# A change to a kernel

A Trainium2 kernel in Tile. Each change is traced through the code before it is run; then its result is given, and at the end why.

## The inputs

From the reference program:

~~~python
D_MODEL = 1024
BATCH = 1
SEQ = 512
DEPTH = 2
CHUNK = 64
Q_BLOCK = 128
N_MIXERS = 2
MEM_LEN = 256
MEM_WIDTH = D_MODEL // 4
MEM_HEADS = 4
MEM_HEAD_DIM = MEM_WIDTH // MEM_HEADS
TOKEN_WIDTH = D_MODEL - MEM_WIDTH
MIX_WIDTH = TOKEN_WIDTH + MEM_WIDTH
DIFF_HEAD_DIM = 64
DIFF_HEADS = TOKEN_WIDTH // (2 * DIFF_HEAD_DIM)
DIFF_PROJ = 3 * TOKEN_WIDTH + MEM_WIDTH
GLA_HEADS = 4
GLA_V_DIM = TOKEN_WIDTH // GLA_HEADS
GLA_K_DIM = GLA_V_DIM // 2
GLA_GATE_RANK = 16
GLA_GATE_TAU = 16.0
GLA_PROJ = 2 * GLA_HEADS * GLA_K_DIM + 2 * TOKEN_WIDTH + GLA_GATE_RANK + MEM_WIDTH
REL_BUCKETS = 32
REL_MAX_DIST = 128
D_FF = ((8 * D_MODEL // 3 + 127) // 128) * 128
CONV_WIDTH = 3
EPS = 1e-6
N_DIFF_LAYERS = (DEPTH + N_MIXERS - 1) // N_MIXERS
N_GLA_LAYERS = DEPTH // N_MIXERS
kernel_name = 'hybrid_diffattn_gla_memxattn_convffn'
_drawn_inputs = setup_inputs
def setup_inputs(seed: int = 0) -> dict:
    key = jax.random.key(seed)
    ks = jax.random.split(key, 21)
    f32 = jnp.float32
    def nrm(k, shape, scale):
        return jax.random.normal(k, shape, f32) * scale
    def gain(k, shape):
        return 1.0 + 0.05 * jax.random.normal(k, shape, f32)
    return {
        'x': nrm(ks[0], (BATCH, SEQ, D_MODEL), 1.0),
        'mem': nrm(ks[1], (BATCH, MEM_LEN, D_MODEL), 1.0),
        'rel_bias': nrm(ks[2], (REL_BUCKETS, DIFF_HEADS), 0.5),
        'attn_norm': gain(ks[3], (DEPTH, D_MODEL)),
        'ffn_norm': gain(ks[4], (DEPTH, D_MODEL)),
        'mem_norm': gain(ks[5], (DEPTH, D_MODEL)),
        'w_in_diff': nrm(ks[6], (N_DIFF_LAYERS, D_MODEL, DIFF_PROJ), D_MODEL ** -0.5),
        'diff_qk_norm': gain(ks[7], (N_DIFF_LAYERS, 2, DIFF_HEAD_DIM)),
        'diff_lambda': nrm(ks[8], (N_DIFF_LAYERS, 4, DIFF_HEAD_DIM), 0.1),
        'diff_out_norm': gain(ks[9], (N_DIFF_LAYERS, 2 * DIFF_HEAD_DIM)),
        'w_in_gla': nrm(ks[10], (N_GLA_LAYERS, D_MODEL, GLA_PROJ), D_MODEL ** -0.5),
        'gla_gate_w': nrm(ks[11], (N_GLA_LAYERS, GLA_GATE_RANK, GLA_HEADS * GLA_K_DIM), GLA_GATE_RANK ** -0.5),
        'gla_gate_b': nrm(ks[12], (N_GLA_LAYERS, GLA_HEADS * GLA_K_DIM), 0.1),
        'gla_out_norm': gain(ks[13], (N_GLA_LAYERS, GLA_V_DIM)),
        'w_mem_kv': nrm(ks[14], (DEPTH, D_MODEL, 2 * MEM_WIDTH), D_MODEL ** -0.5),
        'mem_qk_norm': gain(ks[15], (DEPTH, 2, MEM_HEAD_DIM)),
        'w_out': nrm(ks[16], (DEPTH, MIX_WIDTH, D_MODEL), MIX_WIDTH ** -0.5),
        'w_up': nrm(ks[17], (DEPTH, D_MODEL, 2 * D_FF), D_MODEL ** -0.5),
        'conv_w': nrm(ks[18], (DEPTH, CONV_WIDTH, 2 * D_FF), CONV_WIDTH ** -0.5),
        'conv_b': nrm(ks[19], (DEPTH, 2 * D_FF), 0.02),
        'w_down': nrm(ks[20], (DEPTH, D_FF, D_MODEL), D_FF ** -0.5),
    }
def setup_inputs(seed=0):
    import zlib
    import numpy as np
    out = dict(_drawn_inputs(seed))
    spreads = {}
    factors = {'mem_norm': 8.0,
     'gla_gate_b': 3.493,
     'gla_out_norm': 12.316,
     'mem_qk_norm': 8.0,
     'conv_b': 2.956}
    for name, (base, spread) in spreads.items():
        noise = np.random.default_rng([zlib.crc32(name.encode()), seed]).standard_normal(out[name].shape)
        drawn = base * np.exp(spread * noise) if base else spread * noise
        out[name] = __import__('jax').numpy.asarray(drawn.astype(out[name].dtype))
    for name, factor in factors.items():
        out[name] = (out[name] * factor).astype(out[name].dtype)
    return out
~~~

## The kernel

This version passes the check below. Parts that the changes do not touch are left out, as marked.

~~~python
import math
from bisect import bisect
from collections import deque
from contextlib import ExitStack
from itertools import cycle
import concourse.bass as bass
import concourse.tile as tile
from concourse import mybir
from concourse._compat import with_exitstack
F32 = mybir.dt.float32
F32R = mybir.dt.float32r
I32 = mybir.dt.int32
AF = mybir.ActivationFunctionType
ALU = mybir.AluOpType
AX = mybir.AxisListType
PSUM = bass.MemoryType.PSUM
DRAM = bass.MemoryType.DRAM
D = 1024
S = 512
KT = D // 128
NB = S // 128
MEM = 256
DFF = 2816
NJ = 2 * DFF // 128
EPS = 1e-6
LAM_INIT = 0.8 - 0.6 * math.exp(-0.3 * 0)
WTILE = 1024
HALVES = (6, 5)
XS = 36
WB = 6
STEPS, FILL = (8, 16), (4.65, 1.95, 1.8)
TOGETHER = (((0, 2), (0, 0)), ((0, 3),), ((0, 1), (1, 1)), ((1, 2), (1, 0)), ((1, 3),))
NT = 3 * len(TOGETHER)
PREPARE, FINISH = {4: 2, 6: 3, 9: 4, 11: 5}, {6: 0, 8: 1, 11: 2, 13: 3, 16: 4}
MLOGITS, MVALUES = {2: 0, 3: 1, 5: 2, 6: 3}, {5: 0, 8: 1}
K8 = tuple(range(KT))
C4 = tuple(range(4))
PASS = ([[(c, (0, 1, 6, 7, 2)) for c in C4], [(c, (3, 4, 5)) for c in C4]],
        [[(c, (0, 1, 2, 6, 7)) for c in (0, 1, 2)] + [(3, (0, 1, 2))],
         [(c, (3, 4, 5)) for c in (0, 1, 2)] + [(3, (6, 7, 3, 4, 5))]])
def _pieces():
    plan = []
    def piece(key, name, i, ks, *ranges):
        plan.append((key, name, i, ks, ranges))
    for l in range(2):
        if l == 0:
            w = "w_in_diff"
            piece(("qk", 0), w, 0, K8, (0, 256), (768, 1024))
            piece(("vm", 0), w, 0, K8, (1536, 1792), (2304, 2560))
            piece(("kv", 0), "w_mem_kv", 0, K8, (0, 512))
            piece(("qk", 1), w, 0, K8, (256, 512), (1024, 1280))
            piece(("v", 1), w, 0, K8, (1792, 2304))
            piece(("qk", 2), w, 0, K8, (512, 768), (1280, 1536))
            piece(("kv", 1), "w_mem_kv", 1, K8, (0, 512))
        else:
            w = "w_in_gla"
            piece(("gm", 1), w, 0, K8, (2304, 2576))
            for c in range(5):
                piece(("g", c), w, 0, K8, (512 * c, min(512 * c + 512, 2304)))
        for i, part in enumerate(PASS[l]):
            for c, ks in part:
                piece(("o", l, i, c), "w_out", l, ks, (256 * c, 256 * c + 256))
        base = 0
        for nq in HALVES:
            for q in range(base, base + nq):
                piece(("ua", l, q), "w_up", l, K8, (256 * q, 256 * q + 256))
                piece(("ug", l, q), "w_up", l, K8, (DFF + 256 * q, DFF + 256 * q + 256))
            for c in range(4):
                piece(("dn", l, base, c), "w_down", l, tuple(range(2 * base, 2 * base + 2 * nq)),
                      (256 * c, 256 * c + 256))
            base += nq
    return plan
def _blocks():
    out = []
    for key, name, i, ks, ranges in _pieces():
        w = sum(b - a for a, b in ranges)
        step = WTILE // w
        out.append([(name, i, ks[j:j + step], ranges, w) for j in range(0, len(ks), step)])
    return out
class Filler:
    def __init__(self):
        self.q = deque()
        self.credit = 0.0
    def add(self, cost, fn):
        self.q.append((cost, fn))
    def mark(self, name):
        self.q.append((0.0, name))
    def _pop(self):
        cost, fn = self.q.popleft()
        if isinstance(fn, str):
            return fn
        fn()
        self.credit -= cost
        return None
    def fill(self, us):
        self.credit = min(self.credit, 0.0) + us
        while self.q and (self.credit > 0 or isinstance(self.q[0][1], str)):
            self._pop()
    def need(self, name):
        if any(fn == name for _, fn in self.q):
            credit = self.credit
            while self._pop() != name:
                pass
            self.credit = credit
    def flush(self):
        while self.q:
            self._pop()
        self.credit = 0.0
@with_exitstack
def trunk(ctx, tc, head_d, x_t, mem_t, wpack, cols_a_d, cols_d, conv_d, gate_d, rel_bias, diff_lambda, consts, onehot, out):
    nc = tc.nc
    mm = nc.tensor.matmul
    V, A, G = nc.vector, nc.scalar, nc.gpsimd
    perm = ctx.enter_context(tc.tile_pool(name="perm", bufs=1))
    xs = ctx.enter_context(tc.tile_pool(name="xs", bufs=1))
    wp = ctx.enter_context(tc.tile_pool(name="wp", bufs=2))
    cp = ctx.enter_context(tc.tile_pool(name="cp", bufs=4))
    ps = ctx.enter_context(tc.tile_pool(name="ps", bufs=2, space=PSUM))
    dr = ctx.enter_context(tc.tile_pool(name="dr", bufs=1, space=DRAM))
    ctx.enter_context(tc.manual_schedule(engines={mybir.EngineType.PE}))
    def bank(tag):
        return ps.tile([128, 512], F32, name=f"ps_{tag}", tag=tag)
    def xtile():
        return xs.tile([128, S], F32, name="xt", tag="xs", bufs=XS)
    def split_tiles(pool=None, tag="xs", bufs=XS):
        pool = pool or xs
        return (pool.tile([128, S], F32R, name=tag + "h", tag=tag, bufs=bufs),
                pool.tile([128, S], F32R, name=tag + "l", tag=tag, bufs=bufs))
    def small(name, bufs=None):
        return cp.tile([128, 16], F32, name=name, tag=name, bufs=bufs)
    def blk(b, w=128):
        return slice(w * b, w * b + w)
    C = perm.tile([128, 512], F32, name="C")
    ident = C[:, 0:128]
    MP, MF = C[:, 128:256].bitcast(I32), C[:, 256:384].bitcast(I32)
    ones = C[:, 384:512]
    eps = perm.tile([128, 1], F32, name="eps")
    V.memset(eps, EPS)
    def transpose(dst, src):
        n = src.shape[0]
        nc.tensor.transpose(dst, src, ident[:n, :n])
    fed = {}
    def in_turn(ins, *behind):
        key = "A" if ins.ins.engine == mybir.EngineType.Activation else "V"
        if fed:
            for prev in (fed.get(key),) + behind:
                if prev is not None:
                    tc.add_manual_dep(ins.ins, prev.ins.name, mybir.DependencyInfo(
                        mybir.DependencyClass.NoSync, mybir.DependencyReason.DATA), reason="in turn")
            fed[key] = ins
        return ins
    def tables(name):
        tc.keep_in_program_order(A.preload_act_table_set(name))
    def newton(v, y, t):
        in_turn(V.tensor_mul(t, y, y))
        V.scalar_tensor_tensor(t, t, -0.5, v, op0=ALU.mult, op1=ALU.mult)
        V.scalar_tensor_tensor(y, t, 1.5, y, op0=ALU.add, op1=ALU.mult)
# ... lines 158 to 174 left out
    at = [0]
    def split_weights(c, raw, hi, lo, pin=()):
        ins = A.copy(hi[:, c], raw[:, c]), V.tensor_sub(lo[:, c], raw[:, c], hi[:, c].bitcast(F32))
        if fed:
            in_turn(ins[0], fed.get("exp"))
            in_turn(ins[1], fed.get("sum"))
        else:
            for i in pin:
                tc.keep_in_program_order(ins[i])
    def raw_tile():
        return wp.tile([128, WTILE], F32, name="raw", tag="raw", bufs=3)
    def load_raw(raw, n):
        nc.sync.dma_start(raw[:, :n], wpack[at[0], :, :n])
        at[0] += 1
        return raw
# ... lines 190 to 192 left out
    def ahead():
        while len(raw_q) < 3 and done[0] + len(raw_q) < len(order):
            _, n, w = order[done[0] + len(raw_q)]
            raw_q.append(load_raw(raw_tile(), n * w))
    def make_block(raws=None, pin=()):
# ... lines 198 to 206 left out
        hi, lo = (wp.tile([128, WTILE], F32R, name=t, tag=t, bufs=WB) for t in ("whi", "wlo"))
# ... lines 208 to 211 left out
    used = [0]
    def weights(key, by_block=False):
        i = used[0]
        assert plan[i][0] == key, (plan[i][0], key)
        limit = first_of[i] + WB if by_block else first_of[min(i + 2, len(plan))]
        while done[0] < min(max(limit, first_of[i + 1]), len(order)):
            make_block()
        used[0] += 1
        parts, made[i] = made[i], None
        return parts
    def freed(i, k):
        if k in [sum(len(b[2]) for b in blocks[i][:j + 1]) - 1 for j in range(len(blocks[i]))] and done[0] < len(order):
            make_block(pin=(0, 1))
    def split(hi, lo, src, gain, turn=False):
        ins = (A.activation(hi, src, AF.Copy, scale=gain),
               V.scalar_tensor_tensor(lo, src, gain, hi.bitcast(F32), op0=ALU.mult, op1=ALU.subtract))
        if turn:
            in_turn(ins[0])
            in_turn(ins[1])
    F = Filler()
    def gemm(sh, sl, nb, key, w, evac, hook=None):
        got, open_ = [], {}
        piece = [q[0] for q in plan].index(key)
        def unit(b, k0, k1):
            if not got:
                got.extend(weights(key, True))
            if k0 == 0:
                open_[b] = bank("mm")[:, :w]
            p = open_[b]
            for k in range(k0, k1):
                hi, lo = got[k]
                mm(p, sh[k][:, blk(b)], hi, start=k == 0, stop=False)
                mm(p, sh[k][:, blk(b)], lo, start=False, stop=False)
                mm(p, sl[k][:, blk(b)], hi, start=False, stop=k == KT - 1)
                if b == nb - 1:
                    freed(piece, k)
            if k1 == KT:
                if hook is not None and b == 0:
                    hook()
                evac(b, open_.pop(b))
        for b in range(nb):
            for k in range(0, KT, 2):
                F.add(6 * w / 2370.0, lambda b=b, k=k: unit(b, k, k + 2))
    def product(p, parts, n, pairs, ids=None):
        ids = range(len(parts)) if ids is None else ids
        first, last = (ids[0], ids[-1]) if len(ids) == len(parts) else (0, len(parts) - 1)
        for i in ids:
            (hi, lo), (bh, bl) = parts[i], pairs[i]
            mm(p, hi[:, blk(n)], bh, start=i == first, stop=False)
            mm(p, hi[:, blk(n)], bl, start=False, stop=False)
            mm(p, lo[:, blk(n)], bh, start=False, stop=i == last)
    xT = [None] * KT
    xh, xl = [None] * KT, [None] * KT
    xres = dr.tile([KT, 128, S], F32, name="xres")
    bias_d = dr.tile([6, 640], F32, name="bias_d")
    cols_a = perm.tile([128, 32], F32, name="cols_a")
    cols = perm.tile([128, 26], F32, name="cols")
    cv = [perm.tile([128, 4, NJ], F32, name=f"cv{l}") for l in range(2)]
    nlam = perm.tile([128, 1], F32, name="nlam")
    kmT = [None, perm.tile([128, 2, MEM], F32, name="kmT1")]
    vm = [None, perm.tile([128, 2, MEM], F32, name="vm1")]
    r_x = perm.tile([128, 3, 4], F32, name="r_x")
    r_mem = perm.tile([128, 2], F32, name="r_mem")
    def col(i, t=cols):
        return t[:, i:i + 1]
# ... lines 277 to 284 left out
    def group_norm(pool, y, nb, ng, d, on_dve=False):
        ss = small("ss")
        for b in range(0, nb, 2):
            sq = xtile()[:, :2 * ng * d]
            A.activation(sq, y[:, b:b + 2].rearrange("p b n -> p (b n)"), AF.Square)
            V.reduce_sum(ss[:, b * ng:(b + 2) * ng], sq.rearrange("p (g d) -> p g d", d=d), axis=AX.X)
        r = rsqrt(ss[:, :nb * ng], nb * ng, 1.0 / d, on_dve)
        yv = y.rearrange("p b (g d) -> p (b g) d", d=d)
        V.tensor_mul(yv, yv, r.unsqueeze(2).to_broadcast([128, nb * ng, d]))
    def bias_rows(rb, oh, bs):
        for c in (slice(0, 512), slice(512, 640)):
            n = c.stop - c.start
            p = bank("lg")
            mm(p[:6, :n], rb, oh[:, c], start=True, stop=True)
            V.tensor_copy(bs[c.start // 512], p[:6, :n])
    def lam(lv, lp):
        l2 = small("l2", 1)[:, :2]
        lv4 = lv.rearrange("p (a c b) -> p a c b", a=2, c=2)
        V.tensor_mul(lp, lv4[:, :, 0], lv4[:, :, 1])
        V.reduce_sum(l2, lp, axis=AX.X)
        A.activation(l2, l2, AF.Exp)
        V.scalar_tensor_tensor(nlam, l2[:, 1:2], -LAM_INIT, l2[:, 0:1], op0=ALU.add, op1=ALU.subtract)
    tables("natural_log_exp_and_others")
    memT = [xtile() for _ in range(4)]
    first = [bank("mm"), bank("mm"), bank("sm"), bank("sm")]
    def squares(src, acc):
        sq = xtile()
        A.activation(sq, src, AF.Square)
        if acc[0] is not None:
            V.tensor_add(sq, sq, acc[0])
        acc[0] = sq
    def token_rsqrt(tag, sq, nb, y, on_dve=False):
        p = bank(tag)
        for b in range(nb):
            mm(p[:, b:b + 1], sq[:, blk(b)], ones[:, 0:1], start=True, stop=True)
        return rsqrt(p[:, :nb], nb, 1.0 / D, on_dve, y=y)
    def small_vectors():
        for c in (c_dq, c_mq(0), c_mq(1)):
            V.tensor_scalar_mul(c, c, 0.125)
        V.tensor_scalar_mul(c_do, c_do, 1.0 - LAM_INIT)
        for t in range(3):
            V.tensor_scalar_mul(c_go(t), c_go(t), 0.5)
        lam(lv, xtile()[:, 0:128].rearrange("p (a b) -> p a b", a=2))
    E = mybir.EngineType
    load = nc.sync.dma_start
    with tc.tile_pool(name="ini", bufs=1) as ip, tc.manual_schedule(engines={E.Activation, E.DVE, E.Pool, E.SP}):
        idle = ip.tile([128, 512], F32, name="idle")
        rb = ip.tile([32, 6], F32, name="rb")
        oh = ip.tile([32, 640], F32, name="oh")
# ... lines 334 to 339 left out
        raws = [ip.tile([128, WTILE], F32, name=f"raw{i}") for i in range(4)]
        for t in (blk(0, S // 2), blk(1, S // 2)):
            A.dma_start(raws[0][:, t], wpack[0, :, t])
        head = ip.tile([128, 32 + S], F32, name="head")
# ... lines 344 to 351 left out
        at[0] = 4
# ... lines 353 to 358 left out
        parts, acc, split_w = [], [None], [None]
        made.append(parts)
        done[0] = 4
        def operands(k):
            if k % 2 == 0:
                split_w[0] = [wp.tile([128, WTILE], F32R, name=n, tag=n, bufs=WB) for n in ("whi", "wlo")]
            c = blk(k % 2, S)
            hi, lo = split_w[0]
            xh[k], xl[k] = split_tiles()
            if k == 0:
                for t in (blk(0, S // 2), blk(1, S // 2)):
                    V.tensor_copy(hi[:, t], raws[0][:, t])
                V.tensor_sub(lo[:, c], raws[0][:, c], hi[:, c].bitcast(F32))
                for t in (blk(0, S // 2), blk(1, S // 2)):
                    split(xh[0][:, t], xl[0][:, t], xT[0][:, t], col(0, head))
            else:
                split(xh[k], xl[k], xT[k], col(k, head))
                split_weights(c, raws[k // 2], hi, lo)
            parts.append((hi[:, c], lo[:, c]))
            squares(xT[k], acc)
        operands(0)
        for k in range(KT):
# ... lines 381 to 386 left out
            if k == KT - 2:
                for j in range(4):
                    if j == 3:
                        token_rsqrt("lg", acc[0], NB, r_x[:, 0])
                    make_block(second)
                weights(("qk", 0), True)
                small_vectors()
                for c in range(2):
                    load(bias_d[:, 512 * c:min(512 * c + 512, 640)], bs[c])
            hi, lo = parts[k]
            terms = (xh[k], hi), (xh[k], lo), (xl[k], hi)
            full, left, right = slice(0, S), blk(0, S // 2), blk(1, S // 2)
            todo = [(b, i, full) for b in range(NB) for i in range(3)]
            if k == 0:
                todo = [(0, 0, left), (1, 0, left), (0, 0, right), (1, 0, right)] + sorted(
                    [u for u in todo if u[:2] not in ((0, 0), (1, 0))], key=lambda u: u[1])
            for b, i, t in todo:
                xp, w = terms[i]
                mm(first[b][:, t], xp[:, blk(b)], w[:, t], start=k == 0 and i == 0 and t is not right,
                   stop=k == KT - 1 and i == 2)
    load(C[:, 0:384], consts[:, 0:384])
    for i in range(4):
        load(memT[i], mem_t[i])
    for l in range(2):
        load(cv[l].rearrange("p a b -> p (a b)"), conv_d[l])
    mem_acc = [None]
    def mem_squares():
        for i in range(4):
            squares(memT[i], mem_acc)
        sq = mem_acc[0]
        V.tensor_add(sq[:, 0:256], sq[:, 0:256], sq[:, 256:512])
    def mem_kv(l):
        hs, ls = [None] * KT, [None] * KT
        km = [None]
        def operands(ks=range(KT)):
            if l == 0:
                mem_squares()
            if km[0] is None:
                km[0] = xtile().rearrange("p (b n) -> p b n", b=2)
            for k in ks:
                if k % 2 == 0:
                    mh, ml = split_tiles()
                c = blk(k % 2, 256)
                hs[k], ls[k] = mh[:, c], ml[:, c]
                split(hs[k], ls[k], memT[k // 2][:, c], c_mem(l, k))
        def ev(b, p):
            in_turn(A.activation(km[0][:, b], p[:, :256], AF.Copy, scale=r_mem[:, b:b + 1]))
            in_turn(A.activation(vm[l][:, b], p[:, 256:], AF.Copy, scale=r_mem[:, b:b + 1]))
        def keys(tag="lg"):
            F.need(f"kv{l}")
            p = bank(tag)
            for hp in range(2):
                for b in range(2):
                    transpose(p[:, 256 * hp + 128 * b:256 * hp + 128 * b + 128], km[0][:, b, blk(hp)])
            in_turn(A.activation(kmT[l].rearrange("p a b -> p (a b)"), p, AF.Copy, scale=c_mk(l)))
        gemm(hs, ls, 2, ("kv", l), 512, ev,
             (lambda: token_rsqrt("lg", mem_acc[0], 2, r_mem)) if l == 0 else None)
        F.add(0.0, lambda: group_norm(None, km[0], 2, 4, 64))
        F.mark(f"kv{l}")
        return operands, keys
    class MemAttn:
        def __init__(self, pool, l, qm, mix, on_dve):
            self.pool, self.l, self.qm, self.mix, self.on_dve = pool, l, qm, mix, on_dve
            self.live = {}
        def norm(self):
            group_norm(self.pool, self.qm, NB, 4, 64, self.on_dve)
        def queries(self):
            self.qT = [xtile() for _ in range(2)]
            for hp in range(2):
                p = bank("tp")
                for b in range(NB):
                    transpose(p[:, blk(b)], self.qm[:, b, blk(hp)])
                in_turn(A.activation(self.qT[hp], p, AF.Copy, scale=c_mq(self.l)))
        def logits(self, *blocks):
            banks = [(bank(tag), bank(tag)) for _, tag in zip(blocks, ("lg", "sm"))]
            for b, pl in zip(blocks, banks):
                for hp in range(2):
                    for j in range(2):
                        hh = blk(j, 64)
                        mm(pl[j][:, blk(hp, 256)], self.qT[hp][hh, blk(b)], kmT[self.l][hh, hp], start=True, stop=True)
            for b, pl in zip(blocks, banks):
                self.softmax(b, pl)
        def softmax(self, b, pl):
            sm, rc = small("smm")[:, :4], small("rcm")[:, :4]
            for j in range(2):
                nm = small("nmm")
                in_turn(V.tensor_reduce(nm[:, :2], pl[j].rearrange("p (a b) -> p a b", a=2), axis=AX.X, op=ALU.max,
                                        negate=True))
                pe = xtile()
                for hp in range(2):
                    A.activation(pe[:, blk(hp, 256)], pl[j][:, blk(hp, 256)], AF.Exp, bias=nm[:, hp:hp + 1],
                                 accum_out=sm[:, 2 * j + hp:2 * j + hp + 1])
                V.reciprocal(rc[:, blk(j, 2)], sm[:, blk(j, 2)])
                pv = pe.rearrange("p (a b) -> p a b", a=2)
                V.tensor_mul(pv, pv, rc[:, blk(j, 2)].unsqueeze(2).to_broadcast([128, 2, 256]))
                self.live[2 * b + j] = pe
        def turn(self, u):
            pe = self.live[u]
            pt = bank("tp")
            for t in range(4):
                transpose(pt[:, blk(t)], pe[:, blk(t)])
            pT = xtile()
            in_turn((V.tensor_copy if self.l or u % 2 == 0 else A.copy)(pT, pt))
            self.live[u] = pT
        def values(self, pair):
            if pair == 0:
                for hp in range(2):
                    self.mix[6 + hp] = split_tiles() if self.l else split_tiles(self.pool, "mx", 4)
            po = bank("sm")
            for b in range(2):
                pT = [self.live.pop(2 * (2 * pair + b) + j) for j in range(2)]
                for hp in range(2):
                    for kb in range(2):
                        for j in range(2):
                            mm(po[blk(j, 64), blk(2 * hp + b)], vm[self.l][:, kb, blk(2 * hp + j, 64)],
                               pT[j][:, blk(2 * hp + kb)], start=kb == 0, stop=kb == 1)
            for hp in range(2):
                mh, ml = self.mix[6 + hp]
                split(mh[:, blk(pair, 256)], ml[:, blk(pair, 256)], po[:, blk(hp, 256)], 1.0, True)
    def diff_layer(pool, mix, acc):
        r = r_x[:, 0]
        qm = pool.tile([128, NB, MEM], F32, name="qm", bufs=1)
        kmT[0] = pool.tile([128, 2, MEM], F32, name="kmT0", bufs=1)
        vm[0] = pool.tile([128, 2, MEM], F32, name="vm0", bufs=1)
        v0 = pool.tile([128, NB, 256], F32, name="v0", bufs=1)
        v12 = pool.tile([128, NB, 512], F32, name="v12", bufs=1)
        vs = [v0, v12[:, :, 0:256], v12[:, :, 256:512]]
        qk = {}
        def halves(d0, d1):
            def ev(b, p):
                in_turn(A.activation(d0[:, b], p[:, :256], AF.Copy, scale=r[:, b:b + 1]))
                in_turn(A.activation(d1[:, b], p[:, 256:], AF.Copy, scale=r[:, b:b + 1]))
            return ev
        def project_qk(pr):
            qk[pr] = (pool.tile([128, NB, 256], F32, name="qs", bufs=1),
                      pool.tile([128, NB, 256], F32, name="ks", bufs=1))
            gemm(xh, xl, NB, ("qk", pr), 512, halves(*qk[pr]))
            F.mark(f"qk{pr}")
        heads, pairs, scales = {}, {}, []
        def norms(pr, i):
            F.need(f"qk{pr}")
            group_norm(pool, qk[pr][i], NB, 4, 64)
        def prepare(h):
            pr, j = divmod(h, 2)
            t2 = []
            for src, g, nm in zip(qk[pr], (c_dq, c_dk), ("qT", "kT")):
                dst = pool.tile([128, S], F32, name=nm, bufs=3)
                p = bank("tp")
                for b in range(NB):
                    transpose(p[:, blk(b)], src[:, b, blk(j)])
                in_turn(A.activation(dst, p, AF.Copy, scale=g))
                t2.append(dst)
            if j == 0:
                pairs[pr] = dict(s2=small("smd").rearrange("p (m b) -> p m b", b=8), nm=small("nmd"), rc=small("rcd"))
            heads[h] = dict(q=t2[0], k=t2[1], v=vs[pr], j=j, left=NB)
        live = {}
        def members(t):
            pr, s = divmod(t, len(TOGETHER))
            out, at = [], 0
            for j, i in TOGETHER[s]:
                out.append((2 * pr + j, i, 4 * j + i, at))
                at += 128 * (i + 1)
            return pr, out, at
        def bias(h):
            bt = heads[h]["bt"] = pool.tile([128, S], F32, name="bt", bufs=2)
            src = bass.AP(tensor=bias_d.tensor, offset=bias_d[h].offset + 1, ap=[[1, 128], [1, 512]])
            nc.sync.dma_start(bt, src)
            G.memset(bt[0:64, 0:64], -1e30)
        def logits(t):
            pr, group, _ = members(t)
            P = pairs[pr]
            s2, nm, rc = P["s2"], P["nm"], P["rc"]
            for h, _, _, _ in group:
                if "bt" not in heads[h]:
                    bias(h)
            pls = bank("lg"), bank("lg")
            for h, i, _, at in group:
                nk = 128 * (i + 1)
                cuts = (0, nk) if i == 0 else (0, nk // 2, nk)
                for k0, k1 in zip(cuts, cuts[1:]):
                    for m in range(2):
                        hh = blk(m, 64)
                        mm(pls[m][:, at + k0:at + k1], heads[h]["q"][hh, blk(i)], heads[h]["k"][hh, k0:k1],
                           start=True, stop=True)
            e = xtile(), xtile()
            for m in range(2):
                for h, i, g, at in group:
                    c = slice(at, at + 128 * (i + 1))
                    n1 = nm[:, 8 * m + g:8 * m + g + 1]
                    in_turn(V.tensor_tensor_reduce(
                        out=e[m][:, c], in0=pls[m][:, c], in1=heads[h]["bt"][:, 127 + 128 * i::-1], scale=-1.0,
                        scalar=1e38, op0=ALU.add, op1=ALU.min, accum_out=n1))
                    fed["exp"] = A.activation(e[m][:, c], e[m][:, c], AF.Exp, scale=-1.0, bias=n1,
                                              accum_out=s2[:, m, g:g + 1])
            ids = sorted(g for _, _, g, _ in group)
            step = max(ids[-1] - ids[0], 1)
            b, lr = slice(ids[0], ids[-1] + 1, step), slice(8 + ids[0], 9 + ids[-1], step)
            V.reciprocal(rc[:, b], s2[:, 1, b])
            V.scalar_tensor_tensor(rc[:, lr], rc[:, b], nlam, s2[:, 0, b], op0=ALU.mult, op1=ALU.mult)
            for _, i, g, at in group:
                c = slice(at, at + 128 * (i + 1))
                fed["sum"] = V.scalar_tensor_tensor(e[1][:, c], e[1][:, c], rc[:, 8 + g:9 + g], e[0][:, c],
                                                    op0=ALU.mult, op1=ALU.add)
            live[t] = e[1]
        def turn(t):
            _, _, n = members(t)
            pt = bank("tp")
            for c in range(0, n, 128):
                transpose(pt[:, c:c + 128], live[t][:, c:c + 128])
            wT = xtile()
            in_turn(A.copy(wT[:, :n], pt[:, :n]))
            live[t] = wT
        def values(t):
            pr, group, _ = members(t)
            wT = live.pop(t)
            for h, i, _, at in group:
                H = heads[h]
                if "po" not in H:
                    F.need(f"v{pr}")
                    H["po"] = bank("sm")
                for kb in range(i + 1):
                    mm(H["po"][:, blk(i)], wT[:, at + 128 * kb:at + 128 * kb + 128], H["v"][:, kb, blk(H["j"])],
                       start=kb == 0, stop=kb == i)
                H["left"] -= 1
                if H["left"] == 0:
                    output(h, pairs[pr]["s2"][:, 0, 4 * H["j"]:4 * H["j"] + NB])
        def output(h, s0):
            po = heads[h]["po"]
            rs, ss, sq = small("rs0")[:, :NB], small("ss")[:, :NB], xtile()
            V.reciprocal(rs, s0)
            for b in range(NB):
                in_turn(A.activation(sq[:, blk(b)], po[:, blk(b)], AF.Square, scale=rs[:, b:b + 1],
                                     accum_out=ss[:, b:b + 1]))
            y, close = rsqrt(ss, NB, 1.0 / 128, later=True)
            def scale():
                close()
                V.tensor_mul(rs, rs, y)
                o = heads[h]["o"] = pool.tile([128, NB, 128], F32, name="o", bufs=2)
                in_turn(V.tensor_mul(o, po.rearrange("p (b d) -> p b d", d=128),
                                     rs.unsqueeze(2).to_broadcast([128, NB, 128])))
            scales.append(scale)
        def finish(h):
            p = bank("tp")
            for b in range(NB):
                transpose(p[:, blk(b)], heads[h]["o"][:, b])
            mh, ml = split_tiles()
            split(mh, ml, p, c_do, True)
            mix[h] = (mh, ml)
        qk[0] = (pool.tile([128, NB, 256], F32, name="qs", bufs=1),
                 pool.tile([128, NB, 256], F32, name="ks", bufs=1))
        ev = halves(*qk[0])
        for b in range(NB):
            ev(b, first[b])
        norms(0, 0)
        norms(0, 1)
        gemm(xh, xl, NB, ("vm", 0), 512, halves(v0, qm))
        F.mark("v0")
        ops0, keys0 = mem_kv(0)
        F.fill(12.0)
        prepare(0)
        F.fill(2.5)
        prepare(1)
        ops0()
        F.fill(5.0)
        ma = MemAttn(pool, 0, qm, mix, False)
        fed["on"] = None
        for t in range(NT + 3):
            if t == 0:
                project_qk(1)
                gemm(xh, xl, NB, ("v", 1), 512, lambda b, p: in_turn(A.activation(
                    v12[:, b], p, AF.Copy, scale=r[:, b:b + 1])))
                F.mark("v1")
                project_qk(2)
            if t == 4:
                ops1, keys1 = mem_kv(1)
            if 4 <= t < 8:
                ops1((2 * t - 8, 2 * t - 7))
            if t == 2:
                keys0("tp")
            if t == 14:
                keys1("tp")
            if t == 10:
                load_x(x_t)
                out_proj(0, mix, 0, None)
            if t == 16:
                rest = out_proj(0, mix, 1, acc, 5)
            f = FILL[bisect(STEPS, t)]
            new = t == 5
            if t in PREPARE and t > 4:
                prepare(PREPARE[t])
            if t < NT and not new:
                logits(t)
            if t in FINISH:
                finish(FINISH[t])
            if 0 <= t - 2 < NT:
                values(t - 2)
            if t < NT and new:
                logits(t)
            F.fill(f)
            if 0 <= t - 1 < NT:
                turn(t - 1)
            while scales:
                scales.pop()()
            if t - 1 in MLOGITS:
                ma.turn(2 * MLOGITS[t - 1])
            if t in MVALUES:
                ma.values(MVALUES[t])
            if t in MLOGITS:
                ma.logits(MLOGITS[t])
            if t == NT + 2:
                F.flush()
            if t == 0:
                F.need("v0")
                ma.norm()
            F.fill(f / 2)
            if t == 4:
                prepare(PREPARE[t])
            if t in (3, 7):
                norms((t + 1) // 4, 0)
                norms((t + 1) // 4, 1)
            F.fill(f / 2)
            if t - 1 in MLOGITS:
                ma.turn(2 * MLOGITS[t - 1] + 1)
            if t == 1:
                ma.queries()
            if t == NT + 2:
                finish(5)
        fed.clear()
        rest()
        F.flush()
    def gla_layer(pool, mix, acc):
        r = r_x[:, 2]
        qm = pool.tile([128, NB, MEM], F32, name="qm", bufs=1)
        q = pool.tile([128, NB, 384], F32, name="q", bufs=1)
        k = pool.tile([128, NB, 384], F32, name="k", bufs=1)
        v = pool.tile([128, NB, 768], F32, name="gv", bufs=1)
        rr = pool.tile([128, NB, 768], F32, name="rr", bufs=1)
        gl = pool.tile([128, NB, 16], F32, name="gl", bufs=1)
        gl3, gw3 = split_tiles()
        gl3, gw3 = gl3[:96], gw3[:96, :384]
        rq, rh = small("rq", 2), small("rh", 1)
        def scales():
            token_rsqrt("sm", acc[0], NB, r_x[:, 2], True)
            V.tensor_scalar_mul(rq[:, :NB], r, 96.0 ** -0.5)
            V.tensor_scalar_mul(rh[:, :NB], r, 0.5)
        def copy(dst, src, b, sc=r):
            A.activation(dst, src, AF.Copy, scale=sc[:, b:b + 1])
        def ev_gl(b, p):
            copy(gl[:, b], p[:, :16], b)
            copy(qm[:, b], p[:, 16:], b)
        def ev_r(b, p, off, w):
            th = xtile()[:, :w]
            d = rr[:, b, off:off + w]
            A.activation(th, p, AF.Tanh, scale=rh[:, b:b + 1])
            copy(d, p, b)
            V.scalar_tensor_tensor(d, th, 1.0, d, op0=ALU.add, op1=ALU.mult)
        def ev0(b, p):
            copy(q[:, b], p[:, :384], b, rq)
            copy(k[:, b, :128], p[:, 384:], b)
        def ev1(b, p):
            copy(k[:, b, 128:], p[:, :256], b)
            copy(v[:, b, :256], p[:, 256:], b)
        gemm(xh, xl, NB, ("gm", 1), 272, ev_gl, scales)
        F.flush()
        gemm(xh, xl, NB, ("g", 0), 512, ev0)
        gemm(xh, xl, NB, ("g", 1), 512, ev1)
        F.mark("qk")
        gemm(xh, xl, NB, ("g", 2), 512, lambda b, p: copy(v[:, b, 256:], p, b))
        F.mark("v")
        gemm(xh, xl, NB, ("g", 3), 512, lambda b, p: ev_r(b, p, 0, 512))
        F.mark("r0")
        gemm(xh, xl, NB, ("g", 4), 256, lambda b, p: ev_r(b, p, 512, 256))
        F.mark("r1")
        ma = MemAttn(pool, 1, qm, mix, True)
        G.memset(gl3.bitcast(F32), 1.0)
        G.memset(gl3[32:64].bitcast(F32), 0.0)
# ... lines 763 to 767 left out
        V.tensor_sub(gw3[64:96], gw[64:96], gw3[64:96].bitcast(F32))
        F.fill(1.0)
        p = bank("tp")
        for b in range(NB):
            transpose(p[:16, blk(b)], gl[:, b])
# ... lines 773 to 781 left out
        for h in range(4):
# ... lines 783 to 789 left out
            sums.append(pool.tile([96, S], F32, name=f"gs{h}", bufs=1))
# ... lines 791 to 826 left out
        def products(h):
# ... lines 828 to 834 left out
            x = qx[h] = pool.tile([96, NB, 192], F32, name="qx", bufs=2)
# ... lines 836 to 842 left out
        def scores(h):
            pp = bank("lg")
            for b in range(NB):
                mm(pp[:, blk(b)], ke[:, blk(b)], qi[:, blk(b)], start=True, stop=True)
            V.copy_predicated(sv, MF.unsqueeze(1).to_broadcast([128, NB, 128]),
                              pp.rearrange("p (b n) -> p b n", b=NB))
        def past_scores(h, b2):
            pp = bank("lg")
            for b in (2 * b2, 2 * b2 + 1):
                mm(pp[:, blk(b % 2, 192)], ki[:, blk(b)], qx[h][:, b], start=True, stop=True)
            pv = pp[:, :384].rearrange("p (b c n) -> p b c n", b=2, c=3)
            V.copy_predicated(
                sv[:, 2 * b2:2 * b2 + 2].rearrange("p b (c n) -> p b c n", c=2),
                MP.rearrange("p (c n) -> p c n", c=2).unsqueeze(1).to_broadcast([128, 2, 2, 64]), pv[:, :, 0:3:2])
            A.copy(sv[0:64, 2 * b2:2 * b2 + 2, 64:128], pv[0:64, :, 1])
        def turn_keys(h):
            pt = bank("tp")
            for b in range(3):
                transpose(pt[:, blk(b, 96)], ed[:, blk(b)])
            kd[h] = pool.tile([128, 3, 96], F32, name="kd", bufs=1)
            A.copy(kd[h].rearrange("p b d -> p (b d)"), pt[:, :288])
        state = {}
        def states(h, b2):
# ... lines 866 to 871 left out
            for b in bs:
                sl = p[:96, blk(b % 2, 192)]
                sn = pool.tile([96, 192], F32, name="st", bufs=4)
# ... lines 875 to 879 left out
        def outputs(h, b2):
            hv = blk(h, 192)
            if b2 == 0:
                o_[h] = pool.tile([128, NB, 192], F32, name="go", bufs=2)
            po = bank("sm")
            for b in (2 * b2, 2 * b2 + 1):
                oc = blk(b % 2, 192)
                mm(po[:, oc], s[:, blk(b)], v[:, b, hv], start=True, stop=b == 0)
                if b:
                    mm(po[:, oc], qx[h][:, b, 0:128], state[b - 1], start=False, stop=True)
            A.copy(o_[h][:, 2 * b2:2 * b2 + 2].rearrange("p b d -> p (b d)"), po[:, :384])
        def gate(pair):
            F.need(f"r{pair}")
            for h in (2 * pair, 2 * pair + 1):
                V.tensor_mul(rr[:, :, blk(h, 192)], rr[:, :, blk(h, 192)], o_[h])
        def finish(pair):
            for t in range(3 * pair, 3 * pair + 3):
                p = bank("tp")
                for b in range(NB):
                    transpose(p[:, blk(b)], rr[:, b, blk(t)])
                mh, ml = split_tiles()
                split(mh, ml, p, c_go(t % 3))
                mix[t] = (mh, ml)
                F.fill(1.2)
        decays(0)
        F.need("qk")
        F.fill(2.5)
        products(0)
        F.fill(2.5)
        f = 3.6
        for h in range(4):
            scores(h)
            past_scores(h, 0)
            F.fill(f)
            past_scores(h, 1)
            turn_keys(h)
            if h < 3:
                decays(h + 1)
            F.fill(f)
            states(h, 0)
            states(h, 1)
            if h < 3:
                products(h + 1)
            F.fill(f)
            if h == 2:
                gate(0)
            outputs(h, 0)
            outputs(h, 1)
            group_norm(pool, o_[h], NB, 1, 192, True)
            F.fill(f)
            if h == 2:
                finish(0)
                load_x(xres)
                out_proj(1, mix, 0, None)
        gate(1)
        F.fill(5.6)
        finish(1)
        F.flush()
    def load_x(src):
        for k in range(KT):
            xT[k] = xtile()
            nc.sync.dma_start(xT[k], src[k])
    def update(n, p, gain, acc):
        in_turn(V.tensor_add(xT[n], xT[n], p))
        if gain is None:
            return
        xh[n], xl[n] = split_tiles()
        split(xh[n], xl[n], xT[n], gain(n))
        squares(xT[n], acc)
    def out_proj(l, mix, part, acc, late=None):
        got, kk = {}, dict(PASS[l][part])
        turns = cycle(("mm", "mm", "sm", "sm") if late is not None else ("mm", "sm") if acc else ("mm",))
        def unit(n, i):
            c, ks = n // 2, kk[n // 2]
            if i == 0:
                if c not in got:
                    got[c] = weights(("o", l, part, c))
                got["p", n] = bank(next(turns))
            p = got["p", n]
            product(p, got[c], n % 2, [mix[k] for k in ks], (i,))
            if i == len(ks) - 1:
                update(n, p, None if acc is None else (lambda k: c_ffn(l, k)), acc)
        def give(units):
            for u in units:
                F.add(0.65, lambda u=u: unit(*u))
        units = [(2 * c + n, i) for c, ks in PASS[l][part] for n in range(2) for i in range(len(ks))]
        if (l, part) == (0, 0):
            units[:10] = sorted(units[:10], key=lambda u: u[1] // 2)
        if late is None:
            return give(units)
        early = [u for u in units if u[0] < 4 and kk[u[0] // 2][u[1]] != late]
        give([u for u in early if u[0] < 3])
        return lambda: give([u for u in early if u[0] == 3] + [u for u in units if u not in early])
    def ffn(pool, l, acc):
        rB = pool.tile([128, S], F32, name="rB", bufs=1)
        us = [pool.tile([128, S + 128], F32, name=f"u{i}", bufs=1)[:, :S + 2] for i in range(4)]
        for u in us:
            G.memset(u[:, 0:2], 0.0)
        nu = [0]
        def up(parts, n):
            i = nu[0]
            nu[0] += 1
            p = bank("mm" if i % 4 < 2 else "sm")
            product(p, parts, n, list(zip(xh, xl)))
            return p, us[i % 4]
        def conv(p, u, j):
            V.tensor_mul(u[:, 2:], p, rB)
            c = pool.tile([128, S], F32, name="cvo", bufs=6)
            A.activation(c, u[:, 2:], AF.Identity, scale=cv[l][:, 2, j:j + 1], bias=cv[l][:, 3, j:j + 1])
            V.scalar_tensor_tensor(c, u[:, 1:S + 1], cv[l][:, 1, j:j + 1], c, op0=ALU.mult, op1=ALU.add)
            V.scalar_tensor_tensor(c, u[:, 0:S], cv[l][:, 0, j:j + 1], c, op0=ALU.mult, op1=ALU.add)
            return c
        def row_scales(sq):
            p = bank("tp")
            mm(p, ones, sq, start=True, stop=True)
            v, t = xtile(), xtile()
            A.activation(rB, p, AF.Ln, scale=1.0 / D, bias=eps)
            V.tensor_scalar(v, p, 1.0 / D, EPS, op0=ALU.mult, op1=ALU.add)
            A.activation(rB, rB, AF.Exp, scale=-0.5)
            newton(v, rB, t)
        base = 0
        for half, nq in enumerate(HALVES):
            mids = []
            for q in range(base, base + nq):
                wa = weights(("ua", l, q))
                wg = None
                for n in range(2):
                    ua = up(wa, n)
                    wg = wg or weights(("ug", l, q))
                    if q == 0 and n == 0:
                        row_scales(acc[0])
                    ug = up(wg, n)
                    ca = conv(*ua, 2 * q + n)
                    cg = conv(*ug, 22 + 2 * q + n)
                    A.activation(cg, cg, AF.Silu)
                    V.tensor_mul(ca, ca, cg)
                    mh, ml = split_tiles() if len(mids) < 5 else split_tiles(pool, "mid", 18)
                    A.copy(mh, ca)
                    V.tensor_sub(ml, ca, mh.bitcast(F32))
                    mids.append((mh, ml))
            last = half == 1
            if last and l == 0:
                tables("natural_log_exp_and_others")
            acc2 = [None]
            for c in range(4):
                pn = bank("lg"), bank("tp")
                parts = weights(("dn", l, base, c))
                for n in range(2):
                    product(pn[n], parts, n, mids)
                for n in range(2):
                    if last and l == 1 and c == 3 and n == 1:
                        for t, queue in ((blk(0, S // 2), nc.sync), (blk(1, S // 2), nc.scalar)):
                            V.tensor_add(xT[7][:, t], xT[7][:, t], pn[n][:, t])
# ... lines 1033 to 1041 left out
    acc = None
    for l in range(2):
        with tc.tile_pool(name=f"at{l}", bufs=2) as pool:
# ... lines 1045 to 1052 left out
        with tc.tile_pool(name=f"ff{l}", bufs=2) as pool:
# ... lines 1054 to 1057 left out
    same = (i[:, None] // 64) == (i[None, :] // 64)
# ... lines 1059 to 1070 left out
def kernel(**inputs):
# ... lines 1072 to 1079 left out
    def wide(a, n):
        return a.reshape(n, 128).T
    blocks = [b for piece in _blocks() for b in piece]
    wpack = np.zeros((len(blocks), 128, WTILE), np.float32)
    for i, (name, l, ks, ranges, w) in enumerate(blocks):
# ... lines 1085 to 1107 left out
    for name, a in layouts.items():
        a = np.ascontiguousarray(a)
        arrays[f"in_{name}_dram"] = a
        args.append(nc.dram_tensor(f"in_{name}_dram", a.shape, mybir.dt.from_np(a.dtype),
                                   kind="ExternalInput").ap())
    args.append(nc.dram_tensor("out_0_dram", (KT, 128, S), F32, kind="ExternalOutput").ap())
# ... lines 1114 to 1118 left out
~~~

## The check

Each version is built for the chip and then run in the instruction-level simulator with its race detector on. The run must end, and the outputs must be finite and agree with the reference within bounds. A version can fail by a data race, a semaphore race, a deadlock, NaN or inf, wrong values, a read of memory that it has not written, or a refusal by the build. The simulator fills memory that was never written with NaN and refuses most reads of bytes that still belong to an earlier tile. Tile gives a tile its slot at its first write; tiles of one tag take their slots in the order in which the code first writes them, while other ready work may be reordered; a deadlock over slots is found when the kernel is built.

## Change 1, to the kernel above

~~~diff
--- before.py
+++ after.py
@@ -28,14 +28,14 @@
 HALVES = (6, 5)
 XS = 36
 WB = 6
-STEPS, FILL = (8, 16), (4.65, 1.95, 1.8)
+STEPS, FILL = (8, 11, 16), (3.25, 3.4, 2.1, 2.2)
 TOGETHER = (((0, 2), (0, 0)), ((0, 3),), ((0, 1), (1, 1)), ((1, 2), (1, 0)), ((1, 3),))
 NT = 3 * len(TOGETHER)
-PREPARE, FINISH = {4: 2, 6: 3, 9: 4, 11: 5}, {6: 0, 8: 1, 11: 2, 13: 3, 16: 4}
-MLOGITS, MVALUES = {2: 0, 3: 1, 5: 2, 6: 3}, {5: 0, 8: 1}
+PREPARE, FINISH = {4: 2, 5: 3, 9: 4, 11: 5}, {6: 0, 8: 1, 11: 2, 13: 3, 16: 4}
+MLOGITS, MVALUES = {13: 0, 14: 1, 15: 2, 16: 3}, {16: 0}
 K8 = tuple(range(KT))
 C4 = tuple(range(4))
-PASS = ([[(c, (0, 1, 6, 7, 2)) for c in C4], [(c, (3, 4, 5)) for c in C4]],
+PASS = ([[(c, (0, 1, 2)) for c in C4], [(c, (3, 4, 6, 7, 5)) for c in C4]],
         [[(c, (0, 1, 2, 6, 7)) for c in (0, 1, 2)] + [(3, (0, 1, 2))],
          [(c, (3, 4, 5)) for c in (0, 1, 2)] + [(3, (6, 7, 3, 4, 5))]])
 def _pieces():
@@ -46,11 +46,11 @@
         if l == 0:
             w = "w_in_diff"
             piece(("qk", 0), w, 0, K8, (0, 256), (768, 1024))
-            piece(("vm", 0), w, 0, K8, (1536, 1792), (2304, 2560))
+            piece(("v", 0), w, 0, K8, (1536, 2048))
+            piece(("qk", 1), w, 0, K8, (256, 512), (1024, 1280))
             piece(("kv", 0), "w_mem_kv", 0, K8, (0, 512))
-            piece(("qk", 1), w, 0, K8, (256, 512), (1024, 1280))
-            piece(("v", 1), w, 0, K8, (1792, 2304))
             piece(("qk", 2), w, 0, K8, (512, 768), (1280, 1536))
+            piece(("vm", 2), w, 0, K8, (2048, 2560))
             piece(("kv", 1), "w_mem_kv", 1, K8, (0, 512))
         else:
             w = "w_in_gla"
@@ -419,9 +419,9 @@
         hs, ls = [None] * KT, [None] * KT
         km = [None]
         def operands(ks=range(KT)):
-            if l == 0:
-                mem_squares()
             if km[0] is None:
+                if l == 0:
+                    mem_squares()
                 km[0] = xtile().rearrange("p (b n) -> p b n", b=2)
             for k in ks:
                 if k % 2 == 0:
@@ -508,9 +508,9 @@
         qm = pool.tile([128, NB, MEM], F32, name="qm", bufs=1)
         kmT[0] = pool.tile([128, 2, MEM], F32, name="kmT0", bufs=1)
         vm[0] = pool.tile([128, 2, MEM], F32, name="vm0", bufs=1)
-        v0 = pool.tile([128, NB, 256], F32, name="v0", bufs=1)
-        v12 = pool.tile([128, NB, 512], F32, name="v12", bufs=1)
-        vs = [v0, v12[:, :, 0:256], v12[:, :, 256:512]]
+        v01 = pool.tile([128, NB, 512], F32, name="v01", bufs=1)
+        v2 = pool.tile([128, NB, 256], F32, name="v2", bufs=1)
+        vs = [v01[:, :, 0:256], v01[:, :, 256:512], v2]
         qk = {}
         def halves(d0, d1):
             def ev(b, p):
@@ -602,7 +602,7 @@
             for h, i, _, at in group:
                 H = heads[h]
                 if "po" not in H:
-                    F.need(f"v{pr}")
+                    F.need(f"v{pr // 2 * 2}")
                     H["po"] = bank("sm")
                 for kb in range(i + 1):
                     mm(H["po"][:, blk(i)], wT[:, at + 128 * kb:at + 128 * kb + 128], H["v"][:, kb, blk(H["j"])],
@@ -639,40 +639,38 @@
             ev(b, first[b])
         norms(0, 0)
         norms(0, 1)
-        gemm(xh, xl, NB, ("vm", 0), 512, halves(v0, qm))
+        gemm(xh, xl, NB, ("v", 0), 512, lambda b, p: A.activation(v01[:, b], p, AF.Copy, scale=r[:, b:b + 1]))
         F.mark("v0")
-        ops0, keys0 = mem_kv(0)
         F.fill(12.0)
         prepare(0)
         F.fill(2.5)
         prepare(1)
-        ops0()
-        F.fill(5.0)
+        F.flush()
         ma = MemAttn(pool, 0, qm, mix, False)
         fed["on"] = None
         for t in range(NT + 3):
             if t == 0:
                 project_qk(1)
-                gemm(xh, xl, NB, ("v", 1), 512, lambda b, p: in_turn(A.activation(
-                    v12[:, b], p, AF.Copy, scale=r[:, b:b + 1])))
-                F.mark("v1")
+                ops0, keys0 = mem_kv(0)
                 project_qk(2)
-            if t == 4:
+                gemm(xh, xl, NB, ("vm", 2), 512, halves(v2, qm))
+                F.mark("v2")
                 ops1, keys1 = mem_kv(1)
-            if 4 <= t < 8:
-                ops1((2 * t - 8, 2 * t - 7))
-            if t == 2:
+            if t < 4:
+                ops0((2 * t, 2 * t + 1))
+            if 8 <= t < 12:
+                ops1((2 * t - 16, 2 * t - 15))
+            if t == 12:
                 keys0("tp")
-            if t == 14:
-                keys1("tp")
-            if t == 10:
+            if t == 12:
                 load_x(x_t)
                 out_proj(0, mix, 0, None)
             if t == 16:
+                keys1("tp")
                 rest = out_proj(0, mix, 1, acc, 5)
             f = FILL[bisect(STEPS, t)]
             new = t == 5
-            if t in PREPARE and t > 4:
+            if t in (5, 11):
                 prepare(PREPARE[t])
             if t < NT and not new:
                 logits(t)
@@ -694,20 +692,23 @@
             if t in MLOGITS:
                 ma.logits(MLOGITS[t])
             if t == NT + 2:
-                F.flush()
-            if t == 0:
-                F.need("v0")
+                ma.turn(7)
+            if t == 11:
+                F.need("v2")
                 ma.norm()
             F.fill(f / 2)
-            if t == 4:
+            if t in (4, 9):
                 prepare(PREPARE[t])
-            if t in (3, 7):
-                norms((t + 1) // 4, 0)
-                norms((t + 1) // 4, 1)
+            if t in (3, 8):
+                norms((t + 2) // 5, 0)
+                norms((t + 2) // 5, 1)
             F.fill(f / 2)
-            if t - 1 in MLOGITS:
+            if t == NT + 2:
+                ma.values(1)
+                F.flush()
+            elif t - 1 in MLOGITS:
                 ma.turn(2 * MLOGITS[t - 1] + 1)
-            if t == 1:
+            if t == 12:
                 ma.queries()
             if t == NT + 2:
                 finish(5)
@@ -948,7 +949,7 @@
         squares(xT[n], acc)
     def out_proj(l, mix, part, acc, late=None):
         got, kk = {}, dict(PASS[l][part])
-        turns = cycle(("mm", "mm", "sm", "sm") if late is not None else ("mm", "sm") if acc else ("mm",))
+        turns = cycle(("mm", "mm", "lg", "lg") if l == 0 and late is not None else ("mm", "mm", "sm", "sm") if late is not None else ("mm", "sm") if acc else ("mm",))
         def unit(n, i):
             c, ks = n // 2, kk[n // 2]
             if i == 0:
@@ -963,11 +964,11 @@
             for u in units:
                 F.add(0.65, lambda u=u: unit(*u))
         units = [(2 * c + n, i) for c, ks in PASS[l][part] for n in range(2) for i in range(len(ks))]
-        if (l, part) == (0, 0):
-            units[:10] = sorted(units[:10], key=lambda u: u[1] // 2)
         if late is None:
             return give(units)
         early = [u for u in units if u[0] < 4 and kk[u[0] // 2][u[1]] != late]
+        if l == 0:
+            early.sort(key=lambda u: u[1] > 1)
         give([u for u in early if u[0] < 3])
         return lambda: give([u for u in early if u[0] == 3] + [u for u in units if u not in early])
     def ffn(pool, l, acc):
~~~

### Trace

1. Hunks in order.
- Constants: four fill rates; head 3 prepared at t=5; `MLOGITS` at t=13..16; `MVALUES` {16: 0}; `PASS[0]` part 0 takes mix (0,1,2), part 1 takes (3,4,6,7,5).
- `_pieces`: order qk0, v0 (1536:2048), qk1, kv0, qk2, vm2 (2048:2560), kv1.
- `operands`: `mem_squares()` only on the first call; tag "xs".
- `v01` [128,4,512] and `v2` [128,4,256] replace `v0`, `v12`; same bytes.
- `values`: marks v0, v0, v2.
- `diff_layer` schedule: gemm order, `ops0`, `ops1`, `keys`, norms and memory attention move; PSUM tags mm, lg, sm, tp; pool tags qs, ks, qT, kT, mx.
- `out_proj`: part 1 of layer 0 cycles mm, mm, lg, lg; a sort is removed and `early.sort` is added.

2. Weights. The queue order v0, qk1, kv0, qk2, vm2, kv1 matches the plan. Columns 1536:2048 are v of pairs 0 and 1. In 2048:2560, 2048:2304 goes to `v2` and 2304:2560 to `qm`, as `halves(v2, qm)` splits it. `pr // 2 * 2` gives 0, 0, 2, the existing marks.

3. Do gemm units of kv0 run before `ops0` has filled `hs`? Each 512-wide unit costs 6·512/2370 = 1.296. `fill` carries only negative credit, so units popped follow the cumulative budget. Each step calls `fill(f)`, `fill(f/2)`, `fill(f/2)`, 6.5 for t<8. After `F.flush()` the queue is qk1 (16 units), kv0 (8), qk2 (16), vm2 (16), kv1 (8). After t=0, 1, 2 the budgets 6.5, 13, 19.5 pop 6, 11, 16 units (16·1.296 = 20.7). kv0 therefore starts at t=3, after `ops0((6, 7))` at the top of that step. All eight `hs` exist by then.

4. kv1 timing. Through t=7 the budget is 52, or 41 units: qk2 ends at unit 40, inside t=7. At 6.8 per step, t=8 reaches 58.8 (46 units), t=9 65.6 (51), t=10 72.4 (56, since 55·1.296 = 71.3 and 56·1.296 = 72.6). Unit 56 is the last of vm2, and credit is −0.17 after it, so only the mark pops. kv1 begins at t=11, after `ops1((6, 7))`. `F.need` pops nothing extra earlier: "qk1" at t=3, "qk2" at t=8 and "v2" at t=11 are already passed. The margin is 0.17, but it holds. At t=11 and 12 the rate is 4.2 per step.

5. The bufs=1 tiles qs and ks. The qk2 evacuations write the slots of qk1, which `prepare(2)` (t=4) and `prepare(3)` (top of t=5) read. qk2 starts at unit 25. Through t=3 the budget 26 pops 21 units; through t=4, 32.5 pops 26 (25·1.296 = 32.4). Units 25 and 26 are k=0..3 of block 0. The first `evac` comes at unit 28, in t=5's fill, after `prepare(3)`. `prepare(1)` precedes qk1 altogether, so no write waits on a later reader.

6. qT and kT, bufs=3. `prepare(3)` at t=5 reuses head 0's slot. Head 0's logits are steps 0, 1, 2, all earlier. Head 4 (t=9) takes head 1's slot, last read at t=4. Head 5 (t=11) takes head 2's, last read at step 7 or 8, group ((1,2),(1,0)) being head 3, so step 7. `logits(10)` needs head 4, prepared late in t=9 after `norms(2, ·)` at t=8. Head 3 is first used at step 7.

7. Memory attention. `ma.norm()` at t=11 follows `qm`'s writes. `keys0` and `ma.queries()` at t=12 precede `ma.logits(0)` at t=13. Turns: t=14 gives 0, 1; t=15 gives 2, 3; t=16 gives 4 then `values(0)`, which pops 0..3, then `logits(3)`, then 5. At t=17 come turn 6, `ma.turn(7)` and `ma.values(1)`, which pops 4..7. The indices close.

8. The "sm" tag has 2 banks. Head 4's `po` opens in `values(10)` at t=12 and is last read in `scale` after `values(12)`, at t=14. Head 5's `po` opens in `values(12)` at t=14 and closes in `scale` at t=16. At t=13, `ma.logits` builds `zip(blocks, ("lg", "sm"))` with one block, so only lg is used. At t=16 `scales.pop()` runs before `ma.values(0)` takes sm, and the slot of head 4 is free. No wait on a later reader arises. `token_rsqrt("lg")` in the kv0 hook at t=3 follows that step's logits readers.

9. Part 0 of `out_proj` at t=12 reads `mix[k] for k in (0,1,2)`; `finish(2)` ran at t=11. It has 24 units of 0.65, 15.6 in all, behind kv1 (10.4). From t=11 the budget is 4.2 per step, 21 through t=15. `keys1` at t=16 finds kv1 done near t=13. About 5 of part 0 remain at t=16.

10. Part 1, given at t=16. `unit` evaluates `[mix[k] for k in ks]` over all of (3,4,6,7,5) on every call, even for i=0. mix[4] is set at t=16 by `finish(4)`, mix[6] and mix[7] by `values(0)` at t=16, and mix[5] only at the final `finish(5)`. The passing code has the same late entry 5, and `product` indexes `pairs[i]` only, so a placeholder list works provided `mix` is prefilled; its creation is left out. `early` for n<3 sorted: six units with i=0,1 (mix 3, 4), then six with i=2,3 (mix 6, 7).

11. When do the mix 6/7 units run? Remaining work at t=16: 10.37+15.6 = 25.97, less 21 less 0.17, about 5.1. At t=16, f=2.2 gives 4.4, leaving 0.7. At t=17 `fill(2.2)` finishes part 0 and pops about three part-1 units, and `fill(1.1)` twice pops about three or four more. The total before `ma.values(1)` is 8.8 − 5.1 = 3.7, which is 5.7 units, so six units. More exactly: total consumed must reach budget 72.4+21+8.8 = 102.2; 64·1.2962 = 82.96, plus 24·0.65 = 98.56, plus 5·0.65 = 101.81 < 102.2, plus a sixth gives 102.46. Exactly six run, all on mix 3 and 4. Forced pops do not charge credit, but none occur: kv1 ends at 82.96, within t=13's 85.0. The mix 6/7 units, which read all 512 columns, run in `F.flush()` after `ma.values(1)` writes columns 256:512.

12. Banks held by those units. Part-1 n=0, 1 take mm, mm and n=2 takes lg, open until `rest()`. Sorted order is (0,0),(0,1),(1,0),(1,1),(2,0),(2,1). No `bank("lg")` is requested at t=17 apart from this, since logits ended at t=14 and memory logits at t=16, whose readers precede. No mm request follows until n=4. In `rest()`, n=3 takes the second lg. The remaining list runs in unit order: (0,4),(1,4),(2,4),(3,4) close each bank, then n=4 reuses mm. `weights` is called for c=0, 1 in order, 2 blocks each at 4 k per block, against WB=6. Each group starts at i=0 and stops at i=4.

13. The "xs" tag, 36 slots, is the remaining pressure. At t=12: xh/xl are last read by vm2 (t=10), so 16 are free. Live are 8 kv1 splits, `km` of layer 1, 8 xT, 6 mix, 2 qT and some 5 transients, about 30. At t=8..10: 16 xh/xl, up to 4 memT, up to 6 splits, `km0` and `km1`, 4 mix, at most 32 with 4 for transients. `km[0]` of layer 1 is unwritten until t=11, so at most 31 held. At t=10: e pair, `live[9]`, `live[8]`, then `wT` after `values(8)` frees one, at most about 35 or 36. At t=11 the 16 are free before the fourth split. This fits. At t=3: 16+4+8+1 accumulator, 29, plus transients, also within 36. `make_block` and `rsqrt` are partly left out.

14. Weighing. No fault is certain. The riskiest new access is the read of mix[6], mix[7] by part 1, closed by `early.sort` together with `ma.values(1)` standing before `F.flush()`. The residual risk is a slot deadlock on "xs" around t=10. The forecast is a pass.

Verdict before the run: it passes the check (chance of passing: 70 in 100).

### Result

The version passed the check.

## Why change 1 passed

A near version deadlocked:

~~~text
DeadlockException: Deadlock detected!
Tile bt_1624 (needed by I-1625, InstDMACopy from kernel.py::553) is waiting for a slot of tag 'bt' (without tag= or offset=, a tile's tag is its name) of pool 'at0' (bufs=2); all of that tag's slots are held by bt_1133, bt_1302.
Tile raw_1345 (needed by I-1346, InstDMACopy from kernel.py::187) is waiting for a slot of tag 'raw' (without tag= or offset=, a tile's tag is its name) of pool 'wp' (bufs=3); all of that tag's slots are held by raw_1044, raw_1056, raw_1081.
Tile ps_tp_1194 (needed by I-1195, InstMatmult from kernel.py::141) is waiting for a slot of tag 'tp' of pool 'ps' (bufs=2); all of that tag's slots are held by ps_tp_1172, ps_tp_1187.
[cut]
~~~

From that version to this one:

~~~diff
--- before.py
+++ after.py
@@ -671,6 +671,6 @@
             f = FILL[bisect(STEPS, t)]
             new = t == 5
-            if t == 11:
-                prepare(5)
+            if t in (5, 11):
+                prepare(PREPARE[t])
             if t < NT and not new:
                 logits(t)
@@ -698,5 +698,5 @@
                 ma.norm()
             F.fill(f / 2)
-            if t in (4, 5, 9):
+            if t in (4, 9):
                 prepare(PREPARE[t])
             if t in (3, 8):
~~~

The place that the near version broke is `qs` and `ks`, both `bufs=1`. The deciding rule comes from the check's slot rule and the code: a `bufs=1` tile gets its slot at its first write, once the earlier tile's readers finish, and `in_turn` chains the ScalarE copies. So issuing `prepare(3)` before qk2's first `evac` keeps that write from waiting on a later reader.

A unit costs 1.2962. The budget of 32.5 through t=4 pops 26 units, and `F.fill(f)` at t=5 raises it to 35.75, which pops unit 28, the first qk2 `evac`. The line `if t in (5, 11):` puts `prepare(3)` ahead of that fill.

The near version ran it under `if t in (4, 5, 9):`, after the fill. The copy into the new `ks` waited for the k transposes of `prepare(3)`. Those needed a `tp` bank, and the copies that free both banks stood behind it in turn. This fits the message: ps_tp_1194 waits while ps_tp_1172 and ps_tp_1187, likely the banks of `turn(4)` and the q transposes, hold both slots. The `bt` and `raw` waits are likely downstream. That deadlock arose in the build, so no program resulted.

The kernel before the change was protected the same way: `prepare(3)` stood at the top of t=6, with 59 units popped and the `evac` at unit 60. A chip run of this version is not run.

The trace in hindsight. The forecast was right. Step 5 decided it: unit 28 falls after `prepare(3)`. Step 14 named the mix[6], mix[7] read as riskiest instead; no run shows that fault.

Step 4, "credit is −0.17", is false: 56·1.2962 = 72.59 against 72.4 gives −0.19, and its "The margin is 0.17" carries the same error. Step 11, "less 21 less 0.17, about 5.1", has the wrong sign: 25.97 − 21 + 0.19 = 5.16. Its exact recount of six units holds.

Step 10 rested on the left-out creation of `mix`. Step 13 was an estimate that rested partly on the left-out `make_block` and `rsqrt`. The result settles both doubts for this version: `mix` is indexable, and the 36 "xs" slots suffice.

To carry over. When steps or fill rates move around a queue of deferred work, compute at which `F.fill` a `bufs=1` tile is first rewritten. Check that the last reader of the old tile is issued before that point, since the engines involved keep a fixed order.
